# A change to a kernel

A Trainium2 kernel in Tile. Each change is traced through the code before it is run; then its result is given, and at the end why.

## The inputs

From the reference program:

~~~python
D_MODEL = 2048
BATCH = 1
SEQ = 256
DEPTH = 1
CHUNK = 64
Q_BLOCK = 128
FOX_HEADS = 8
FOX_HEAD_DIM = 128
FOX_WIDTH = FOX_HEADS * FOX_HEAD_DIM
CONV_WIDTH = 1024
CONV_K = 3
N_BRANCHES = 2
PLE_DIM = 256
N_GROUPS = 4
EXPERTS_PER_GROUP = 8
N_EXPERTS = N_GROUPS * EXPERTS_PER_GROUP
TOP_K_IN_GROUP = 2
EXPERT_FF = 512
NORM_EPS = 1e-6
IN_COLS = 3 * FOX_WIDTH + FOX_HEADS + 3 * CONV_WIDTH + N_BRANCHES * D_MODEL
kernel_name = "hybrid_fox_shortconv_hiermoe_block"
_drawn_inputs = setup_inputs
def setup_inputs(seed: int = 0) -> dict:
    key = jax.random.key(seed)
    ks = jax.random.split(key, 20)
    f32 = jnp.float32
    D, L = D_MODEL, DEPTH
    nrm = lambda k, shape, fan_in: jax.random.normal(k, shape, f32) * (fan_in ** -0.5)
    gain = lambda k, shape: 1.0 + 0.01 * jax.random.normal(k, shape, f32)
    return {
        "x": jax.random.normal(ks[0], (BATCH, SEQ, D), f32),
        "p": jax.random.normal(ks[1], (DEPTH, BATCH, SEQ, PLE_DIM), f32),
        "g_mix": gain(ks[2], (L, D)),
        "w_in": nrm(ks[3], (L, D, IN_COLS), D),
        "b_f": jax.random.uniform(ks[4], (L, FOX_HEADS), f32, 1.0, 4.0),
        "conv_w": nrm(ks[5], (L, CONV_K, CONV_WIDTH), CONV_K),
        "w_branch_a": nrm(ks[6], (L, FOX_WIDTH, D), FOX_WIDTH),
        "w_branch_b": nrm(ks[7], (L, CONV_WIDTH, D), CONV_WIDTH),
        "w_out": nrm(ks[8], (L, D, D), D),
        "g_ffn": gain(ks[9], (L, D)),
        "w_router_group": nrm(ks[10], (L, D, N_GROUPS), D),
        "b_router_group": 0.01 * jax.random.normal(ks[11], (L, N_GROUPS), f32),
        "w_router_expert": nrm(ks[12], (L, D, N_EXPERTS), D),
        "b_router_expert": 0.01 * jax.random.normal(ks[13], (L, N_EXPERTS), f32),
        "w_gate_up": nrm(ks[14], (L, N_EXPERTS, D, 2 * EXPERT_FF), D),
        "w_down": nrm(ks[15], (L, N_EXPERTS, EXPERT_FF, D), EXPERT_FF),
        "g_ple": gain(ks[16], (L, D)),
        "w_ple_gate": nrm(ks[17], (L, D, D), D),
        "w_ple_proj": nrm(ks[18], (L, PLE_DIM, D), PLE_DIM),
        "g_final": gain(ks[19], (D,)),
    }
def setup_inputs(seed=0):
    import zlib
    import numpy as np
    out = dict(_drawn_inputs(seed))
    spreads = {}
    factors = {'g_mix': 3.024,
     'g_ffn': 4.388,
     'b_router_group': 6.888,
     'b_router_expert': 8.0,
     'g_ple': 8.0,
     'g_final': 5.838}
    for name, (base, spread) in spreads.items():
        noise = np.random.default_rng([zlib.crc32(name.encode()), seed]).standard_normal(out[name].shape)
        drawn = base * np.exp(spread * noise) if base else spread * noise
        out[name] = __import__('jax').numpy.asarray(drawn.astype(out[name].dtype))
    for name, factor in factors.items():
        out[name] = (out[name] * factor).astype(out[name].dtype)
    return out
~~~

## The kernel

This version passes the check below. Parts that the changes do not touch are left out, as marked.

~~~python
from contextlib import ExitStack
import concourse.bass as bass
import concourse.tile as tile
from concourse import mybir
from concourse._compat import with_exitstack
F32 = mybir.dt.float32
FR = mybir.dt.float32r
BF = mybir.dt.bfloat16
I32 = mybir.dt.int32
U32 = mybir.dt.uint32
AF = mybir.ActivationFunctionType
OP = mybir.AluOpType
AX = mybir.AxisListType
P = 128
T = 256
NT = 2
D = 2048
KD = D // P
H = 8
FW = 1024
CW = 1024
NG = 4
EPG = 8
NE = 32
FF = 512
PD = 256
CAP = 32
EPS = 1e-6
BIG = 1024.0
NEG = -1.0e30
LOOK = 3
@with_exitstack
def block_kernel(
    ctx: ExitStack,
    tc: tile.TileContext,
    x, p, g_mix, w_in, b_f, conv_w, w_branch_a, w_branch_b, w_out, g_ffn,
    w_router_group, b_router_group, w_router_expert, b_router_expert,
    w_gate_up, w_down, g_ple, w_ple_gate, w_ple_proj, g_final, out,
):
    nc = tc.nc
    V, S, G, PE, SY = nc.vector, nc.scalar, nc.gpsimd, nc.tensor, nc.sync
    const = ctx.enter_context(tc.tile_pool(name="const", bufs=1))
    small = ctx.enter_context(tc.tile_pool(name="small", bufs=2))
    blocks = ctx.enter_context(tc.tile_pool(name="blocks", bufs=1))
    ev = ctx.enter_context(tc.tile_pool(name="ev", bufs=2))
    psum = ctx.enter_context(tc.tile_pool(name="psum", bufs=4, space=bass.MemoryType.PSUM))
    ctx.enter_context(tc.manual_schedule())
    uid = [0]
    def nm(s):
        uid[0] += 1
        return f"{s}_{uid[0]}"
    def acc():
        return psum.tile([P, 512], F32, name=nm("acc"), tag="acc")
    def tmp():
        return psum.tile([P, 512], F32, name=nm("tmp"), tag="tmp")
    def blk(b, shape, dt=F32):
        return blocks.tile(shape, dt, name=nm(f"b{b}"), tag=f"b{b}")
    xs = [blk(21 + t, [P, D]) for t in range(NT)]
    xr = x.rearrange("o (t p) d -> p (o t) d", p=P)
    def load_x(c):
        for t in range(NT):
            SY.dma_start(out=xs[t][:, c * 512:(c + 1) * 512], in_=xr[:, t, c * 512:(c + 1) * 512])
    load_x(0)
    jp = const.tile([P, P], I32, name="jp")
    G.iota(jp, pattern=[[1, P]], base=0, channel_multiplier=-1)
    ident = const.tile([P, P], F32, name="ident")
    V.tensor_scalar(ident, jp, 0.0, None, op0=OP.is_equal)
    gp = const.tile([72, P], F32, name="gp")
    S.dma_start(out=gp[0:16, :], in_=g_mix.rearrange("o (c p) -> (o c) p", p=P))
    S.dma_start(out=gp[16:32, :], in_=g_ffn.rearrange("o (c p) -> (o c) p", p=P))
    S.dma_start(out=gp[32:48, :], in_=g_ple.rearrange("o (c p) -> (o c) p", p=P))
    S.dma_start(out=gp[48:72, :], in_=conv_w.rearrange("o j (c p) -> (o j c) p", p=P))
    bfb = const.tile([P, H], F32, name="bfb")
    rb = const.tile([P, NG + NE], F32, name="rb")
    wr = const.tile([P, KD, NG + NE], F32, name="wr")
    pTt = const.tile([P, 2, T], F32, name="pTt")
    gps = tmp()
    PE.transpose(gps[:, 0:72], gp, ident[0:72, 0:72])
    gc = const.tile([P, 72], F32, name="gc")
    V.tensor_copy(gc, gps[:, 0:72])
    tri = const.tile([P, P], F32, name="tri")
    V.tensor_scalar(tri, jp, 0.0, None, op0=OP.is_ge)
    ones = const.tile([P, P], F32, name="ones")
    V.memset(ones, 1.0)
    ntri = const.tile([P, T], F32, name="ntri")
    V.tensor_scalar(ntri[:, 0:P], jp, 0.0, -1.0, op0=OP.is_ge, op1=OP.mult)
    V.memset(ntri[:, P:T], -1.0)
    mask = const.tile([P, P], F32, name="mask")
    V.tensor_scalar(mask, jp, 0.0, NEG, op0=OP.is_gt, op1=OP.mult)
    strib = const.tile([P, P], BF, name="strib")
    V.tensor_scalar(strib, jp, 0.0, None, op0=OP.is_gt)
    onesb = const.tile([P, P], BF, name="onesb")
    V.memset(onesb, 1.0)
    iof = const.tile([P, NE], F32, name="iof")
    G.iota(iof, pattern=[[1, NE]], base=0, channel_multiplier=0, allow_small_or_imprecise_dtypes=True)
    iob = const.tile([P, CAP], F32, name="iob")
    V.tensor_scalar(iob, iof[:, 0:CAP], -BIG, None, op0=OP.add)
    LG = const.tile([P, NT, 8], F32, name="LG")
    V.memset(LG, NEG)
    def rms(dst, parts):
        n = parts.shape[-1]
        ms = small.tile([P, NT], F32, name=nm("ms"), tag="ms")
        V.reduce_sum(ms, parts, axis=AX.X)
        V.tensor_scalar(ms, ms, 1.0 / D, EPS, op0=OP.mult, op1=OP.add)
        sq = small.tile([P, NT], F32, name=nm("sq"), tag="sq")
        S.activation(sq, ms, AF.Sqrt)
        V.reciprocal(dst, sq)
        t1 = small.tile([P, NT], F32, name=nm("t1"), tag="t1")
        V.tensor_mul(t1, dst, dst)
        V.tensor_mul(t1, t1, ms)
        V.tensor_scalar(t1, t1, -0.5, 1.5, op0=OP.mult, op1=OP.add)
        V.tensor_mul(dst, dst, t1)
    def split(h, l, src, scale=None):
        if scale is None:
            S.activation(h, src, AF.Copy)
            V.tensor_sub(l, src, h.bitcast(F32))
        else:
            S.activation(h, src, AF.Copy, scale=scale)
            V.scalar_tensor_tensor(l, src, scale, h.bitcast(F32), op0=OP.mult, op1=OP.subtract)
    fillers = []
    def pump(n=1):
        while n > 0 and fillers:
            try:
                next(fillers[0])
                n -= 1
            except StopIteration:
                fillers.pop(0)
    def drain():
        while fillers:
            pump()
    def rotate(lst):
        lst.append(lst.pop(0))
        return lst[-1]
    EARLY = [2, 3, 8, 9, 10, 11, 12, 13]
    free = EARLY + [18, 19, 20, 14, 15, 16, 17, 6, 7, 0, 1]
    def rot_blk(shape):
        return blk(rotate(free), shape)
    def retire(*bs):
        for b in bs:
            free.remove(b)
    class Experts:
        def __init__(self, alloc):
            self.alloc = alloc
            self.q = []
            self.n = 0
        def load_to(self, n):
            while self.n < min(n, 12 * NE):
                e, c = divmod(self.n, 12)
                if c < 8:
                    wt = self.alloc([P, 2, 2 * FF])
                    SY.dma_start(out=wt, in_=w_gate_up[0, e, 2 * c * P:(2 * c + 2) * P, :].rearrange(
                        "(k p) n -> p k n", p=P))
                else:
                    wt = self.alloc([P, D])
                    SY.dma_start(out=wt, in_=w_down[0, e, (c - 8) * P:(c - 7) * P, :])
                self.q.append(wt)
                self.n += 1
        def get(self, n):
            self.load_to(n + 1)
            return self.q.pop(0)
    ex1 = Experts(rot_blk)
    class Gemm:
        def __init__(self, spool, load):
            self.sp = spool
            self.load = load
            self.halves = []
            self.ns = 0
            self.nl = 0
            self.i = 0
            self.cur = {}
        def add(self, src, col, n, ks, acts, evac, before=None):
            cell = {}
            for k in range(0, ks, 2):
                self.halves.append((src, col, n, ks, k, acts, evac, before, cell))
        def load_to(self, j):
            while self.nl < min(j, len(self.halves)):
                src, col, n, ks, k, acts, evac, before, cell = self.halves[self.nl]
                if k % 4 == 0:
                    w = self.load([P, 4, n])
                    SY.dma_start(out=w, in_=src[0, k * P:(k + 4) * P, col:col + n].rearrange(
                        "(k p) n -> p k n", p=P))
                    cell[k] = w
                self.nl += 1
        def split_to(self, j):
            self.load_to(j)
            while self.ns < min(j, len(self.halves)):
                src, col, n, ks, k, acts, evac, before, cell = self.halves[self.ns]
                w = cell[k - k % 4]
                sb = self.sp([P, 2, 2, n])
                split(sb[:, 0], sb[:, 1], w[:, k % 4:k % 4 + 2, :])
                self.cur[self.ns] = sb
                self.ns += 1
        def run(self, upto=None, per=1):
            end = len(self.halves) if upto is None else upto
            while self.i < end:
                i = self.i
                src, col, n, ks, k, acts, evac, before, cell = self.halves[i]
                self.split_to(i + 1)
                if k == 0:
                    if before:
                        before()
                    cell["ps"] = [acc() for _ in range(NT)]
                self.split_to(i + 1 + LOOK)
                sb = self.cur.pop(i)
                for kk in range(2):
                    for t in range(NT):
                        ah, al = acts(k + kk, t)
                        o = cell["ps"][t][:, 0:n]
                        PE.matmul(o, ah, sb[:, 0, kk, :], start=(k + kk == 0), stop=False)
                        PE.matmul(o, ah, sb[:, 1, kk, :], start=False, stop=False)
                        PE.matmul(o, al, sb[:, 0, kk, :], start=False, stop=(k + kk == ks - 1))
                if k + 2 == ks:
                    evac(cell["ps"])
                self.i += 1
                if ks == KD and src is w_out and self.i % 3 == 0:
                    ex1.load_to(min(ex1.n + 1, len(EARLY)))
                pump(per)
    def pairs(h, l):
        return lambda k, t: (h[:, k, t * P:(t + 1) * P], l[:, k, t * P:(t + 1) * P])
    HT_H, HT_L = (0, 1), (2, 3)
    MG = ((4, 5), (6, 7))
    RING = [18, 19, 20]
    SPLIT = [14, 15, 16, 17]
    def ring(shape):
        return blk(rotate(RING), shape)
    def sblk(shape):
        return blk(rotate(SPLIT), shape, FR)
    r1 = const.tile([P, NT], F32, name="r1")
    rq = const.tile([P, NT], F32, name="rq")
    r2 = const.tile([P, NT], F32, name="r2")
    ss1 = const.tile([P, NT, 4], F32, name="ss1")
    ss2 = const.tile([P, NT, 4], F32, name="ss2")
    rps = None
    if True:
        hTh = [blk(b, [P, 8, T], FR) for b in HT_H]
        hTl = [blk(b, [P, 8, T], FR) for b in HT_L]
        def hact(k, t):
            sl = slice(t * P, (t + 1) * P)
            return hTh[k // 8][:, k % 8, sl], hTl[k // 8][:, k % 8, sl]
        g = Gemm(sblk, ring)
        def make_h(c4):
            for c in range(4 * c4, 4 * c4 + 4, 2):
                pv = tmp().rearrange("p (c t) -> p c t", c=2)
                for cc in range(2):
                    for t in range(NT):
                        PE.transpose(pv[:, cc, t * P:(t + 1) * P], xs[t][:, (c + cc) * P:(c + cc + 1) * P], ident)
                for cc in range(2):
                    split(hTh[c // 8][:, c % 8 + cc, :], hTl[c // 8][:, c % 8 + cc, :], pv[:, cc, :], gc[:, c + cc:c + cc + 1])
        qT = blk(4, [P, H, T])
        kT = blk(5, [P, H, T])
        vs = blk(6, [P, NT, FW])
        fs = small.tile([P, NT, H], F32, name="fs", tag="fs", bufs=1)
        ath = blk(8, [P, H, T], FR)
        atl = blk(9, [P, H, T], FR)
        bmh = blk(10, [P, H, T], FR)
        bml = blk(11, [P, H, T], FR)
        def norm1():
            for t in range(NT):
                for c in range(4):
                    jk = ev.tile([P, 512], F32, name=nm("jk"), tag="lg")
                    S.activation(jk, xs[t][:, c * 512:(c + 1) * 512], AF.Square, accum_out=ss1[:, t, c:c + 1])
                    if c % 2:
                        yield
            rms(r1, ss1)
            V.tensor_scalar(rq, r1, float(P) ** -0.5, None, op0=OP.mult)
            yield
        def late_loads():
            G.dma_start(out=bfb, in_=b_f.broadcast_to([P, H]))
            G.dma_start(out=rb[:, 0:NG], in_=b_router_group.broadcast_to([P, NG]))
            G.dma_start(out=rb[:, NG:], in_=b_router_expert.broadcast_to([P, NE]))
            G.dma_start(out=wr[:, :, 0:NG], in_=w_router_group.rearrange("o (k p) c -> p (o k) c", p=P))
            G.dma_start(out=wr[:, :, NG:], in_=w_router_expert.rearrange("o (k p) c -> p (o k) c", p=P))
            G.dma_start(out=psb, in_=p.rearrange("l o (t p) c -> p (l o t) c", p=P))
            yield
            for t in range(NT):
                pt = tmp()
                for c in range(2):
                    PE.transpose(pt[:, c * P:(c + 1) * P], psb[:, t, c * P:(c + 1) * P], ident)
                V.tensor_copy(pTt[:, :, t * P:(t + 1) * P], pt[:, 0:2 * P].rearrange("p (c t) -> p c t", c=2))
                yield
        psb = blk(13, [P, NT, PD])
        fillers.append(norm1())
        fillers.append(late_loads())
        def scaled(dst, ps, r, n=512):
            S.activation(dst[:, 0, :], ps[0][:, 0:n], AF.Copy, scale=r[:, 0:1])
            V.tensor_scalar(dst[:, 1, :], ps[1][:, 0:n], r[:, 1:2], None, op0=OP.mult)
        def qk_evac(dst, j, r):
            def f(ps):
                sbt = blk(12, [P, NT, 512])
                scaled(sbt, ps, r)
                def gen():
                    yield
                    for t in range(NT):
                        pt = tmp().rearrange("p (h t) -> p h t", h=4)
                        for h in range(4):
                            PE.transpose(pt[:, h, :], sbt[:, t, h * P:(h + 1) * P], ident)
                        V.tensor_copy(dst[:, 4 * j:4 * j + 4, t * P:(t + 1) * P], pt)
                        yield
                fillers.append(gen())
            return f
        for j in range(2):
            g.add(w_in, j * 512, 512, KD, hact, qk_evac(qT, j, rq))
        for j in range(2):
            g.add(w_in, FW + j * 512, 512, KD, hact, qk_evac(kT, j, r1))
        def attention():
            z = fs
            ab = small.tile([P, NT, H], F32, name="ab", tag="ab", bufs=1)
            S.activation(ab, z, AF.Abs)
            S.activation(ab, ab, AF.Exp, scale=-1.0)
            S.activation(ab, ab, AF.Ln, bias=1.0)
            lf = small.tile([P, NT, H], F32, name="lf", tag="lf", bufs=1)
            V.scalar_tensor_tensor(lf, z, 0.0, ab, op0=OP.min, op1=OP.subtract)
            yield
            cp = tmp()
            PE.matmul(cp[:, 0:H], tri, lf[:, 0, :], start=True, stop=True)
            PE.matmul(cp[:, H:2 * H], ones, lf[:, 0, :], start=True, stop=False)
            PE.matmul(cp[:, H:2 * H], tri, lf[:, 1, :], start=False, stop=True)
            cs = small.tile([P, NT, H], F32, name="cs", tag="cs", bufs=1)
            V.tensor_copy(cs, cp[:, 0:2 * H].rearrange("p (t h) -> p t h", t=NT))
            yield
            ncB = blk(7, [P, H, T])
            mb = mask[:, None, :].to_broadcast([P, 2, P])
            for h2 in range(0, H, 2):
                pn = tmp().rearrange("p (h t) -> p h t", h=2)
                for h in range(2):
                    PE.matmul(pn[:, h, :], lf[:, 0, h2 + h:h2 + h + 1].to_broadcast([P, P]), ntri,
                              start=True, stop=False)
                    PE.matmul(pn[:, h, P:T], lf[:, 1, h2 + h:h2 + h + 1].to_broadcast([P, P]), ntri[:, 0:P],
                              start=False, stop=True)
                S.activation(ncB[:, h2:h2 + 2, 0:P], pn[:, :, 0:P], AF.Copy)
                V.tensor_add(ncB[:, h2:h2 + 2, P:T], pn[:, :, P:T], mb)
                yield
            def logits(h):
                pl = tmp()
                PE.matmul(pl[:, 0:P], qT[:, h, 0:P], kT[:, h, 0:P], start=True, stop=True)
                PE.matmul(pl[:, P:P + T], qT[:, h, P:T], kT[:, h, :], start=True, stop=True)
                lg = ev.tile([P, 384], F32, name=nm("lg"), tag="lg")
                V.scalar_tensor_tensor(lg[:, 0:P], pl[:, 0:P], cs[:, 0, h:h + 1], ncB[:, h, 0:P],
                                       op0=OP.add, op1=OP.add)
                V.tensor_add(lg[:, 0:P], lg[:, 0:P], mask)
                V.scalar_tensor_tensor(lg[:, P:384], pl[:, P:384], cs[:, 1, h:h + 1], ncB[:, h, :],
                                       op0=OP.add, op1=OP.add)
                m = small.tile([P, 4], F32, name=nm("m"), tag="m")
                V.reduce_max(m[:, 0:1], lg[:, 0:P], axis=AX.X, negate=True)
                V.reduce_max(m[:, 1:2], lg[:, P:384], axis=AX.X, negate=True)
                S.activation(lg[:, 0:P], lg[:, 0:P], AF.Exp, bias=m[:, 0:1], accum_out=m[:, 2:3])
                S.activation(lg[:, P:384], lg[:, P:384], AF.Exp, bias=m[:, 1:2], accum_out=m[:, 3:4])
                V.reciprocal(m[:, 2:4], m[:, 2:4])
                V.tensor_scalar(lg[:, 0:P], lg[:, 0:P], m[:, 2:3], None, op0=OP.mult)
                V.tensor_scalar(lg[:, P:384], lg[:, P:384], m[:, 3:4], None, op0=OP.mult)
                return lg
            def ptrans(lg):
                pt = tmp()
                for i in range(3):
                    PE.transpose(pt[:, i * P:(i + 1) * P], lg[:, i * P:(i + 1) * P], ident)
                ptb = ev.tile([P, 384], F32, name=nm("pt"), tag="pt")
                S.activation(ptb, pt[:, 0:384], AF.Copy)
                return ptb
            def pv(h, ptb):
                po = tmp()
                PE.matmul(po[:, 0:T], vs[:, 0, h * P:(h + 1) * P], ptb[:, 0:T], start=True, stop=False)
                PE.matmul(po[:, P:T], vs[:, 1, h * P:(h + 1) * P], ptb[:, T:384], start=False, stop=True)
                split(ath[:, h, :], atl[:, h, :], po[:, 0:T])
# ... lines 364 to 375 left out
            def f(ps):
                n = 344 if j < 2 else 336
                for t in range(NT):
                    o = vs[:, t, j * 344:j * 344 + n]
                    if t == 0:
                        S.activation(o, ps[t][:, 0:n], AF.Copy, scale=r1[:, t:t + 1])
                    else:
                        V.tensor_scalar(o, ps[t][:, 0:n], r1[:, t:t + 1], None, op0=OP.mult)
                    if j == 2:
                        V.scalar_tensor_tensor(fs[:, t, :], ps[t][:, n:344], r1[:, t:t + 1], bfb,
                                               op0=OP.mult, op1=OP.add)
                if j == 2:
                    fillers.append(attention())
# ... lines 389 to 394 left out
        GA = C0 + CW
        GB = GA + D
        conv = {}
        def u_evac(j):
            def f(ps):
                ub = blk(12, [P, 2, NT, 512])
                scaled(ub[:, 0], ps, r1)
                conv["u"] = ub
            return f
        def cg_evac(j):
            def f(ps):
                us = conv["u"][:, 0]
                for t in range(NT):
                    V.scalar_tensor_tensor(us[:, t, :], ps[t], r1[:, t:t + 1], us[:, t, :],
                                           op0=OP.mult, op1=OP.mult)
                zy = blk(13, [P, 2, 4, T])
                zT, yT = zy[:, 0], zy[:, 1]
                conv["y"] = yT
                def gen():
                    yield
                    for t in range(NT):
                        pt = tmp().rearrange("p (h t) -> p h t", h=4)
                        for h in range(4):
                            PE.transpose(pt[:, h, :], us[:, t, h * P:(h + 1) * P], ident)
                        S.activation(zT[:, :, t * P:(t + 1) * P], pt, AF.Copy)
                        yield
                    for c in range(4):
                        w = [gc[:, 48 + 8 * k + 4 * j + c:49 + 8 * k + 4 * j + c] for k in range(3)]
                        V.tensor_scalar(yT[:, c, :], zT[:, c, :], w[2], None, op0=OP.mult)
                        V.scalar_tensor_tensor(yT[:, c, 1:T], zT[:, c, 0:T - 1], w[1], yT[:, c, 1:T],
                                               op0=OP.mult, op1=OP.add)
                        V.scalar_tensor_tensor(yT[:, c, 2:T], zT[:, c, 0:T - 2], w[0], yT[:, c, 2:T],
                                               op0=OP.mult, op1=OP.add)
                        if c % 2:
                            yield
                fillers.insert(0, gen())
            return f
        def bg_evac(j):
            def f(ps):
                sbt = conv["u"][:, 1]
                scaled(sbt, ps, r1)
                yT = conv["y"]
                def gen():
                    yield
                    for t in range(NT):
                        pt = tmp().rearrange("p (h t) -> p h t", h=4)
                        for h in range(4):
                            PE.transpose(pt[:, h, :], sbt[:, t, h * P:(h + 1) * P], ident)
                        sl = slice(t * P, (t + 1) * P)
                        V.tensor_mul(yT[:, :, sl], pt, yT[:, :, sl])
                        split(bmh[:, 4 * j:4 * j + 4, sl], bml[:, 4 * j:4 * j + 4, sl], yT[:, :, sl])
                        yield
                fillers.insert(0, gen())
# ... lines 448 to 454 left out
        def gate_evac(which):
            def f(ps):
                if which == "a":
                    sig["t"] = blk(12, [P, 2, NT, 512])
                sg = sig["t"][:, "ab".index(which)]
                for t in range(NT):
                    S.activation(sg[:, t, :], ps[t], AF.Sigmoid, scale=r1[:, t:t + 1])
                sig[which] = sg
            return f
        def a_evac(ps):
            sg = sig["a"]
            for t in range(NT):
                V.tensor_mul(sg[:, t, :], ps[t], sg[:, t, :])
        def b_evac(n):
            def f(ps):
                sa, sb_ = sig["a"], sig["b"]
                for t in range(NT):
                    V.tensor_mul(sb_[:, t, :], ps[t], sb_[:, t, :])
                    V.tensor_add(sa[:, t, :], sa[:, t, :], sb_[:, t, :])
                def gen():
                    yield
                    for t in range(NT):
                        pt = tmp().rearrange("p (h t) -> p h t", h=4)
                        for h in range(4):
                            PE.transpose(pt[:, h, :], sa[:, t, h * P:(h + 1) * P], ident)
                        mh, ml = merged[n // 2]
                        c0 = 4 * (n % 2)
                        split(mh[:, c0:c0 + 4, t * P:(t + 1) * P], ml[:, c0:c0 + 4, t * P:(t + 1) * P], pt)
                        yield
                fillers.insert(0, gen())
            return f
        def alloc_merged():
            drain()
            for i, bb in enumerate(MG):
                merged[i] = tuple(blk(b, [P, H, T], FR) for b in bb)
        aact = pairs(ath, atl)
        bact = pairs(bmh, bml)
        for n in range(4):
            g.add(w_in, GA + n * 512, 512, KD, hact, gate_evac("a"))
            g.add(w_in, GB + n * 512, 512, KD, hact, gate_evac("b"))
            g.add(w_branch_a, n * 512, 512, H, aact, a_evac, alloc_merged if n == 0 else None)
            g.add(w_branch_b, n * 512, 512, H, bact, b_evac(n))
        def mact(k, t):
            mh, ml = merged[k // 8]
            return mh[:, k % 8, t * P:(t + 1) * P], ml[:, k % 8, t * P:(t + 1) * P]
        x1g = {}
        def o_evac(n):
            def f(ps):
                sl = slice(n * 512, (n + 1) * 512)
                for t in range(NT):
                    V.tensor_add(xs[t][:, sl], ps[t], xs[t][:, sl])
                for t in range(NT):
                    jk = ev.tile([P, 512], F32, name=nm("jk"), tag="lg")
                    S.activation(jk, xs[t][:, sl], AF.Square, accum_out=ss2[:, t, n:n + 1])
                def gen():
                    nonlocal rps
                    if n == 0:
                        rps = tmp()
                    if n % 2 == 0:
                        x1g["t"] = blk(n // 2, [P, 8, T])
                    xg_ = x1g["t"][:, 4 * (n % 2):4 * (n % 2) + 4, :]
                    if n < 3:
                        yield
                    for t in range(NT):
                        pt = tmp().rearrange("p (h t) -> p h t", h=4)
                        for h in range(4):
                            PE.transpose(pt[:, h, :], xs[t][:, (4 * n + h) * P:(4 * n + h + 1) * P], ident)
                        V.tensor_mul(xg_[:, :, t * P:(t + 1) * P], pt,
                                     gc[:, 16 + 4 * n:20 + 4 * n].unsqueeze(2).to_broadcast([P, 4, P]))
                        yield
                    for h in range(4):
                        k = 4 * n + h
                        PE.matmul(rps[0:NG + NE, 0:T], wr[:, k, :], xg_[:, h, :], start=(k == 0), stop=(k == KD - 1))
                        if h % 2:
                            yield
                fillers.append(gen())
            return f
        for n in range(4):
            g.add(w_out, n * 512, 512, KD, mact, o_evac(n), drain if n == 0 else None)
        for c in range(4):
            g.load_to(2 * c + 1)
            if c < 3:
                load_x(c + 1)
            make_h(c)
            g.split_to(c + 1)
        g.run()
        drain()
        rms(r2, ss2)
        lT = small.tile([NG + NE, T], F32, name="lT", tag="lT", bufs=1)
        V.tensor_copy(lT, rps[0:NG + NE, 0:T])
        pr = tmp()
        for t in range(NT):
            PE.transpose(pr[:, t * 36:(t + 1) * 36], lT[:, t * P:(t + 1) * P], ident[0:36, 0:36])
        LE = small.tile([P, NT, NE], F32, name="LE", tag="LE", bufs=1)
        for t in range(NT):
            V.scalar_tensor_tensor(LG[:, t, 0:NG], pr[:, t * 36:t * 36 + NG], r2[:, t:t + 1], rb[:, 0:NG],
                                   op0=OP.mult, op1=OP.add)
            V.scalar_tensor_tensor(LE[:, t, :], pr[:, t * 36 + NG:(t + 1) * 36], r2[:, t:t + 1], rb[:, NG:],
                                   op0=OP.mult, op1=OP.add)
    gm8 = small.tile([P, NT, 8], F32, name="gm8", tag="gm8", bufs=1)
    gi8 = small.tile([P, NT, 8], U32, name="gi8", tag="gi8", bufs=1)
    for t in range(NT):
        V.max(gm8[:, t, :], LG[:, t, :])
        V.max_index(gi8[:, t, :], gm8[:, t, :], LG[:, t, :])
    gif = small.tile([P, NT, 1], F32, name="gif", tag="gif", bufs=1)
    V.tensor_copy(gif, gi8[:, :, 0:1])
    pen = small.tile([P, NT, NG], F32, name="pen", tag="pen", bufs=1)
    V.tensor_tensor(pen, iof[:, None, 0:NG].to_broadcast([P, NT, NG]), gif.to_broadcast([P, NT, NG]),
                    op=OP.not_equal)
    V.tensor_scalar(pen, pen, NEG, None, op0=OP.mult)
# ... lines 565 to 567 left out
    v8 = small.tile([P, NT, 8], F32, name="v8", tag="v8", bufs=1)
    i8 = small.tile([P, NT, 8], U32, name="i8", tag="i8", bufs=1)
# ... lines 570 to 572 left out
    i2 = small.tile([P, NT, 2], F32, name="i2", tag="i2", bufs=1)
    V.tensor_copy(i2, i8[:, :, 0:2])
    M1 = small.tile([P, NT, NE], F32, name="M1", tag="M1", bufs=1)
    M2 = small.tile([P, NT, NE], F32, name="M2", tag="M2", bufs=1)
    Mb = small.tile([P, NT, NE], BF, name="Mb", tag="Mb", bufs=1)
# ... lines 578 to 585 left out
    pos = const.tile([P, NT, NE], F32, name="pos")
# ... lines 587 to 591 left out
    mx = small.tile([P, 1], F32, name="mx", tag="mx", bufs=1)
    V.reduce_max(mx, cn[:, 0:NE], axis=AX.X)
    ge = small.tile([P, 8], F32, name="ge", tag="ge", bufs=1)
    V.tensor_scalar(ge, iof[:, 0:8], float(CAP), mx[:, 0:1], op0=OP.mult, op1=OP.is_lt)
    nrf = small.tile([P, 1], F32, name="nrf", tag="nrf", bufs=1)
    V.reduce_sum(nrf, ge, axis=AX.X)
    nri = const.tile([P, 1], I32, name="nri")
    V.tensor_copy(nri, nrf)
    iob4 = iob[:, None, :].to_broadcast([P, 4, CAP])
    Wt = const.tile([P, NT, NE], F32, name="Wt")
    def weights():
        gm = small.tile([P, NT], F32, name="gm", tag="gm", bufs=1)
        V.tensor_scalar(gm, gm8[:, :, 0], -1.0, None, op0=OP.mult)
        vm = small.tile([P, NT], F32, name="vm", tag="vm", bufs=1)
        V.tensor_scalar(vm, v8[:, :, 0], -1.0, None, op0=OP.mult)
        sm = small.tile([P, NT, 2], F32, name="sm", tag="sm", bufs=1)
        eg = small.tile([P, NT, 8], F32, name="eg", tag="eg", bufs=1)
        ee = small.tile([P, NT, NE], F32, name="ee", tag="ee", bufs=1)
        pk = small.tile([P, NT, 2], F32, name="pk", tag="pk", bufs=1)
# ... lines 611 to 616 left out
        den = small.tile([P, NT, 1], F32, name="den", tag="den", bufs=1)
        V.reduce_sum(den, pk, axis=AX.X)
        V.reciprocal(den, den)
        V.tensor_tensor(pk, pk, sm[:, :, 0:1].to_broadcast([P, NT, 2]), op=OP.mult)
        V.tensor_tensor(pk, pk, den.to_broadcast([P, NT, 2]), op=OP.mult)
# ... lines 622 to 624 left out
    x2 = [None, None]
    def quad_sel(q):
        SS = ev.tile([P, 2, NT, 4, CAP], F32, name=nm("SS"), tag="lg")
        Sq, Sr = SS[:, 0], SS[:, 1]
        for t in range(NT):
            V.tensor_tensor(Sq[:, t], pos[:, t, 4 * q:4 * q + 4].unsqueeze(2).to_broadcast([P, 4, CAP]), iob4,
                            op=OP.is_equal)
            V.tensor_scalar(Sr[:, t], Sq[:, t], r2[:, t:t + 1], None, op0=OP.mult)
        return Sq, Sr
    def gather(xg, Sr, c4):
        ps = tmp().rearrange("p (c s) -> p c s", c=4)
        for c in range(4):
            k = 4 * c4 + c
            for t in range(NT):
                PE.matmul(ps[:, c, :], xs[t][:, k * P:(k + 1) * P], Sr[:, t].rearrange("p e s -> p (e s)"),
                          start=(t == 0), stop=(t == 1))
        V.tensor_mul(xg[:, 4 * c4:4 * c4 + 4, :], ps,
                     gc[:, 16 + 4 * c4:20 + 4 * c4].unsqueeze(2).to_broadcast([P, 4, P]))
    def quad_wsel(Sq, q):
        SwT = small.tile([P, T], F32, name=nm("SwT"), tag="SwT", bufs=1)
        ps = tmp()
        for t in range(NT):
            Sw = small.tile([P, 4, CAP], F32, name=nm("Sw"), tag="Sw", bufs=1)
            V.tensor_tensor(Sw, Sq[:, t], Wt[:, t, 4 * q:4 * q + 4].unsqueeze(2).to_broadcast([P, 4, CAP]),
                            op=OP.mult)
            PE.transpose(ps[:, t * P:(t + 1) * P], Sw.rearrange("p e s -> p (e s)"), ident)
        V.tensor_copy(SwT, ps[:, 0:T])
        return SwT
    def gate_up(e, i, xg, c, gu, ex):
        wt = ex.get(12 * e + c)
        for kk in range(2):
            k = 2 * c + kk
            wv = wt[:, kk, :].rearrange("p (a b) -> p a b", a=2)
            for j in range(4):
                PE.matmul(gu[32 * j:32 * j + 32, 0:2 * P], xg[:, k, CAP * i:CAP * i + CAP],
                          wv[:, :, P * j:P * j + P], start=(k == 0), stop=(k == KD - 1), tile_position=(0, 32 * j))
    def hidden(gu):
        hh = ev.tile([P, 2, P], F32, name=nm("hh"), tag="pt")
        sg, hT = hh[:, 0], hh[:, 1]
        S.activation(sg, gu[:, 0:P], AF.Sigmoid)
        V.tensor_mul(sg, gu[:, 0:P], sg)
        V.tensor_mul(sg, gu[:, P:2 * P], sg)
        ph = tmp()
        PE.transpose(ph[:, 0:P], sg, ident)
        S.activation(hT, ph[:, 0:P], AF.Copy)
        return hT
    def down(e, i, hT, y4, ex):
        py = acc()
        for f in range(4):
            wt = ex.get(12 * e + 8 + f)
            for c in range(4):
                PE.matmul(py[32 * c:32 * c + 32, :], hT[:, 32 * f:32 * f + 32], wt[:, 512 * c:512 * c + 512],
                          start=(f == 0), stop=(f == 3), tile_position=(0, 32 * c))
        for c in range(4):
            o = y4[CAP * i:CAP * i + CAP, 512 * c:512 * c + 512]
            if c % 2 == 0:
                S.activation(o, py[32 * c:32 * c + 32, :], AF.Copy)
            else:
                V.tensor_copy(o, py[32 * c:32 * c + 32, :])
    def combine(SwT, y4, base):
        for c in range(4):
            sl = slice(512 * c, 512 * c + 512)
            for t in range(NT):
                ps = acc()
                PE.matmul(ps, SwT[:, t * P:(t + 1) * P], y4[:, sl], start=True, stop=True)
                V.tensor_add(x2[t][:, sl], ps, base[t][:, sl])
    ss3 = const.tile([P, NT, 4], F32, name="ss3")
    ss4 = const.tile([P, NT, 4], F32, name="ss4")
    r3 = const.tile([P, NT], F32, name="r3")
    r4 = const.tile([P, NT], F32, name="r4")
    ppl = []
    def ple_proj():
        ws = []
        for c in range(2):
            wt = rot_blk([P, D])
            SY.dma_start(out=wt, in_=w_ple_proj[0, c * P:(c + 1) * P, :])
            ws.append(wt)
        for t in range(NT):
            ppl.append(blk(12 + t, [P, D]))
            for n in range(4):
                ps = acc()
                for c in range(2):
                    PE.matmul(ps, pTt[:, c, t * P:(t + 1) * P], ws[c][:, 512 * n:512 * n + 512],
                              start=(c == 0), stop=(c == 1))
                S.activation(ppl[t][:, 512 * n:512 * n + 512], ps, AF.Copy)
    def experts(ex, first):
        for q in range(8):
# ... lines 712 to 715 left out
            for i in range(4):
# ... lines 717 to 729 left out
                hT = hidden(gu)
                if first and q == 0 and i == 0:
                    weights()
                if i == 0:
                    SwT = quad_wsel(Sq, q)
                if first and q == 7 and i == 1:
                    ple_proj()
                down(e, i, hT, y4, ex)
            if first and q == 0:
                x2[:] = [blk(t, [P, D]) for t in range(NT)]
                combine(SwT, y4, xs)
            else:
                combine(SwT, y4, x2)
    experts(ex1, True)
    gfb = blk(6, [P, D])
    S.dma_start(out=gfb, in_=g_final.rearrange("(o d) -> o d", o=1).broadcast_to([P, D]))
    xT = {}
    def xact(k, t):
        xh, xl = xT[k // 8]
        return xh[:, k % 8, t * P:(t + 1) * P], xl[:, k % 8, t * P:(t + 1) * P]
    PG = [2, 3, 8, 9, 10, 11, 7]
    g2 = Gemm(sblk, lambda sh: blk(rotate(PG), sh))
    def p_evac(n):
        def f(ps):
            sl = slice(512 * n, 512 * n + 512)
            for t in range(NT):
                sg = ev.tile([P, 512], F32, name=nm("sgp"), tag="lg")
                S.activation(sg, ps[t], AF.Sigmoid, scale=r3[:, t:t + 1])
                V.tensor_mul(sg, sg, ppl[t][:, sl])
                V.tensor_add(x2[t][:, sl], x2[t][:, sl], sg)
                S.activation(sg, x2[t][:, sl], AF.Square, accum_out=ss4[:, t, n:n + 1])
        return f
    for n in range(4):
        g2.add(w_ple_gate, n * 512, 512, KD, xact, p_evac(n))
    g2.load_to(2 * len(PG))
    g2.split_to(LOOK + 1)
    nr = nc.values_load(nri[0:1, 0:1], min_val=1, max_val=8)
    with tc.For_i(1, nr, 1):
        V.tensor_scalar(pos, pos, -float(CAP), None, op0=OP.add)
        experts(Experts(ring), False)
    PG += RING
    for i in range(2):
        xT[i] = (blk(4 + i, [P, 8, T], FR), blk(21 + i, [P, 8, T], FR))
    def ple_in(c4):
        for t in range(NT):
            sl = slice(c4 * 512, (c4 + 1) * 512)
            jk = ev.tile([P, 512], F32, name=nm("jk"), tag="lg")
            S.activation(jk, x2[t][:, sl], AF.Square, accum_out=ss3[:, t, c4:c4 + 1])
        for c in range(4 * c4, 4 * c4 + 4, 2):
            pv = tmp().rearrange("p (c t) -> p c t", c=2)
            for cc in range(2):
                for t in range(NT):
                    PE.transpose(pv[:, cc, t * P:(t + 1) * P], x2[t][:, (c + cc) * P:(c + cc + 1) * P], ident)
            for cc in range(2):
                xh, xl = xT[(c + cc) // 8]
                split(xh[:, (c + cc) % 8, :], xl[:, (c + cc) % 8, :], pv[:, cc, :], gc[:, 32 + c + cc:33 + c + cc])
    for c4 in range(4):
        ple_in(c4)
    rms(r3, ss3)
    g2.run()
    rms(r4, ss4)
    orr = out.rearrange("o (t p) d -> p (o t) d", p=P)
    for t in range(NT):
        for h in range(2):
            sl = slice(h * 1024, (h + 1) * 1024)
            V.scalar_tensor_tensor(x2[t][:, sl], x2[t][:, sl], r4[:, t:t + 1], gfb[:, sl], op0=OP.mult, op1=OP.mult)
            SY.dma_start(out=orr[:, t, sl], in_=x2[t][:, sl])
_INS = ["x", "p", "g_mix", "w_in", "b_f", "conv_w", "w_branch_a", "w_branch_b", "w_out", "g_ffn",
        "w_router_group", "b_router_group", "w_router_expert", "b_router_expert",
        "w_gate_up", "w_down", "g_ple", "w_ple_gate", "w_ple_proj", "g_final"]
def kernel(**inputs):
    import numpy as _np
# ... lines 802 to 804 left out
    from concourse.bass_utils import run_bass_kernel_spmd as _run
    nc = _bacc.Bacc("TRN2", target_bir_lowering=False, num_devices=1)
    arrays, args = {}, []
    for name in _INS:
        a = _np.ascontiguousarray(inputs[name])
        arrays[f"in_{name}_dram"] = a
        args.append(nc.dram_tensor(f"in_{name}_dram", a.shape, _mybir.dt.from_np(a.dtype), kind="ExternalInput").ap())
    args.append(nc.dram_tensor("out_0_dram", (1, T, D), _mybir.dt.float32, kind="ExternalOutput").ap())
# ... lines 813 to 817 left out
~~~

## The check

Each version is built for the chip and then run in the instruction-level simulator with its race detector on. The run must end, and the outputs must be finite and agree with the reference within bounds. A version can fail by a data race, a semaphore race, a deadlock, NaN or inf, wrong values, a read of memory that it has not written, or a refusal by the build. The simulator fills memory that was never written with NaN and refuses most reads of bytes that still belong to an earlier tile. Tile gives a tile its slot at its first write; tiles of one tag take their slots in the order in which the code first writes them, while other ready work may be reordered; a deadlock over slots is found when the kernel is built.

## Change 1, to the kernel above

~~~diff
--- before.py
+++ after.py
@@ -43,6 +43,7 @@
     small = ctx.enter_context(tc.tile_pool(name="small", bufs=2))
     blocks = ctx.enter_context(tc.tile_pool(name="blocks", bufs=1))
     ev = ctx.enter_context(tc.tile_pool(name="ev", bufs=2))
+    dram = ctx.enter_context(tc.tile_pool(name="dram", bufs=1, space=bass.MemoryType.DRAM))
     psum = ctx.enter_context(tc.tile_pool(name="psum", bufs=4, space=bass.MemoryType.PSUM))
     ctx.enter_context(tc.manual_schedule())
     uid = [0]
@@ -60,16 +61,16 @@
     def load_x(c):
         for t in range(NT):
             SY.dma_start(out=xs[t][:, c * 512:(c + 1) * 512], in_=xr[:, t, c * 512:(c + 1) * 512])
+    gp = const.tile([72, P], F32, name="gp")
+    SY.dma_start(out=gp[0:16, :], in_=g_mix.rearrange("o (c p) -> (o c) p", p=P))
+    S.dma_start(out=gp[16:32, :], in_=g_ffn.rearrange("o (c p) -> (o c) p", p=P))
+    S.dma_start(out=gp[32:48, :], in_=g_ple.rearrange("o (c p) -> (o c) p", p=P))
+    S.dma_start(out=gp[48:72, :], in_=conv_w.rearrange("o j (c p) -> (o j c) p", p=P))
     load_x(0)
     jp = const.tile([P, P], I32, name="jp")
     G.iota(jp, pattern=[[1, P]], base=0, channel_multiplier=-1)
     ident = const.tile([P, P], F32, name="ident")
     V.tensor_scalar(ident, jp, 0.0, None, op0=OP.is_equal)
-    gp = const.tile([72, P], F32, name="gp")
-    S.dma_start(out=gp[0:16, :], in_=g_mix.rearrange("o (c p) -> (o c) p", p=P))
-    S.dma_start(out=gp[16:32, :], in_=g_ffn.rearrange("o (c p) -> (o c) p", p=P))
-    S.dma_start(out=gp[32:48, :], in_=g_ple.rearrange("o (c p) -> (o c) p", p=P))
-    S.dma_start(out=gp[48:72, :], in_=conv_w.rearrange("o j (c p) -> (o j c) p", p=P))
     bfb = const.tile([P, H], F32, name="bfb")
     rb = const.tile([P, NG + NE], F32, name="rb")
     wr = const.tile([P, KD, NG + NE], F32, name="wr")
@@ -131,8 +132,8 @@
     def rotate(lst):
         lst.append(lst.pop(0))
         return lst[-1]
-    EARLY = [2, 3, 8, 9, 10, 11, 12, 13]
-    free = EARLY + [18, 19, 20, 14, 15, 16, 17, 6, 7, 0, 1]
+    EARLY = [1, 2, 3, 8, 9, 10, 11, 12, 13, 20]
+    free = EARLY + [18, 19, 14, 15, 16, 17, 6, 7, 0]
     def rot_blk(shape):
         return blk(rotate(free), shape)
     def retire(*bs):
@@ -212,7 +213,9 @@
                 if k + 2 == ks:
                     evac(cell["ps"])
                 self.i += 1
-                if ks == KD and src is w_out and self.i % 3 == 0:
+                if src is w_out and 20 in RING and self.nl >= len(self.halves) - 26:
+                    RING.remove(20)
+                if src is w_out and self.i % 3 == 0:
                     ex1.load_to(min(ex1.n + 1, len(EARLY)))
                 pump(per)
     def pairs(h, l):
@@ -265,12 +268,14 @@
             V.tensor_scalar(rq, r1, float(P) ** -0.5, None, op0=OP.mult)
             yield
         def late_loads():
-            G.dma_start(out=bfb, in_=b_f.broadcast_to([P, H]))
-            G.dma_start(out=rb[:, 0:NG], in_=b_router_group.broadcast_to([P, NG]))
-            G.dma_start(out=rb[:, NG:], in_=b_router_expert.broadcast_to([P, NE]))
-            G.dma_start(out=wr[:, :, 0:NG], in_=w_router_group.rearrange("o (k p) c -> p (o k) c", p=P))
-            G.dma_start(out=wr[:, :, NG:], in_=w_router_expert.rearrange("o (k p) c -> p (o k) c", p=P))
-            G.dma_start(out=psb, in_=p.rearrange("l o (t p) c -> p (l o t) c", p=P))
+            for _ in range(6):
+                yield
+            SY.dma_start(out=bfb, in_=b_f.broadcast_to([P, H]))
+            SY.dma_start(out=rb[:, 0:NG], in_=b_router_group.broadcast_to([P, NG]))
+            SY.dma_start(out=rb[:, NG:], in_=b_router_expert.broadcast_to([P, NE]))
+            SY.dma_start(out=wr[:, :, 0:NG], in_=w_router_group.rearrange("o (k p) c -> p (o k) c", p=P))
+            SY.dma_start(out=wr[:, :, NG:], in_=w_router_expert.rearrange("o (k p) c -> p (o k) c", p=P))
+            SY.dma_start(out=psb, in_=p.rearrange("l o (t p) c -> p (l o t) c", p=P))
             yield
             for t in range(NT):
                 pt = tmp()
@@ -305,8 +310,11 @@
         def attention():
             z = fs
             ab = small.tile([P, NT, H], F32, name="ab", tag="ab", bufs=1)
-            S.activation(ab, z, AF.Abs)
+            V.tensor_scalar(ab, z, -1.0, None, op0=OP.mult)
+            V.tensor_tensor(ab, ab, z, op=OP.max)
+            yield
             S.activation(ab, ab, AF.Exp, scale=-1.0)
+            yield
             S.activation(ab, ab, AF.Ln, bias=1.0)
             lf = small.tile([P, NT, H], F32, name="lf", tag="lf", bufs=1)
             V.scalar_tensor_tensor(lf, z, 0.0, ab, op0=OP.min, op1=OP.subtract)
@@ -319,16 +327,20 @@
             V.tensor_copy(cs, cp[:, 0:2 * H].rearrange("p (t h) -> p t h", t=NT))
             yield
             ncB = blk(7, [P, H, T])
-            mb = mask[:, None, :].to_broadcast([P, 2, P])
-            for h2 in range(0, H, 2):
-                pn = tmp().rearrange("p (h t) -> p h t", h=2)
-                for h in range(2):
-                    PE.matmul(pn[:, h, :], lf[:, 0, h2 + h:h2 + h + 1].to_broadcast([P, P]), ntri,
-                              start=True, stop=False)
-                    PE.matmul(pn[:, h, P:T], lf[:, 1, h2 + h:h2 + h + 1].to_broadcast([P, P]), ntri[:, 0:P],
-                              start=False, stop=True)
-                S.activation(ncB[:, h2:h2 + 2, 0:P], pn[:, :, 0:P], AF.Copy)
-                V.tensor_add(ncB[:, h2:h2 + 2, P:T], pn[:, :, P:T], mb)
+            crow = dram.tile([H, T], F32, name="crow")
+            ct = tmp()
+            PE.matmul(ct[0:H, 0:T], lf[:, 0, :], ntri, start=True, stop=False)
+            PE.matmul(ct[0:H, P:T], lf[:, 1, :], ntri[:, 0:P], start=False, stop=True)
+            cts = small.tile([H, T], F32, name="cts", tag="cts", bufs=1)
+            V.tensor_copy(cts, ct[0:H, 0:T])
+            SY.dma_start(out=crow, in_=cts)
+            SY.dma_start(out=ncB, in_=crow.rearrange("h t -> (h t)").rearrange("(o n) -> o n", o=1).broadcast_to(
+                [P, H * T]).rearrange("p (h t) -> p h t", h=H))
+            for _ in range(4):
+                yield
+            for h4 in range(0, H, 4):
+                V.tensor_add(ncB[:, h4:h4 + 4, P:T], ncB[:, h4:h4 + 4, P:T],
+                             mask[:, None, :].to_broadcast([P, 4, P]))
                 yield
             def logits(h):
                 pl = tmp()
@@ -510,9 +522,8 @@
                     nonlocal rps
                     if n == 0:
                         rps = tmp()
-                    if n % 2 == 0:
-                        x1g["t"] = blk(n // 2, [P, 8, T])
-                    xg_ = x1g["t"][:, 4 * (n % 2):4 * (n % 2) + 4, :]
+                        x1g["t"] = blk(0, [P, 2, 4, T])
+                    xg_ = x1g["t"][:, n % 2]
                     if n < 3:
                         yield
                     for t in range(NT):
@@ -530,13 +541,17 @@
                 fillers.append(gen())
             return f
         for n in range(4):
-            g.add(w_out, n * 512, 512, KD, mact, o_evac(n), drain if n == 0 else None)
+            g.add(w_out, n * 512, 512, KD, mact, o_evac(n))
         for c in range(4):
             g.load_to(2 * c + 1)
             if c < 3:
                 load_x(c + 1)
             make_h(c)
-            g.split_to(c + 1)
+            if c:
+                g.run(2 * c - 1, 0)
+        pump(3)
+        g.run(6, 0)
+        pump(3)
         g.run()
         drain()
         rms(r2, ss2)
@@ -669,18 +684,18 @@
         S.activation(hT, ph[:, 0:P], AF.Copy)
         return hT
     def down(e, i, hT, y4, ex):
-        py = acc()
+        py = [acc(), acc()]
         for f in range(4):
             wt = ex.get(12 * e + 8 + f)
             for c in range(4):
-                PE.matmul(py[32 * c:32 * c + 32, :], hT[:, 32 * f:32 * f + 32], wt[:, 512 * c:512 * c + 512],
+                PE.matmul(py[c % 2][32 * c:32 * c + 32, :], hT[:, 32 * f:32 * f + 32], wt[:, 512 * c:512 * c + 512],
                           start=(f == 0), stop=(f == 3), tile_position=(0, 32 * c))
         for c in range(4):
             o = y4[CAP * i:CAP * i + CAP, 512 * c:512 * c + 512]
             if c % 2 == 0:
-                S.activation(o, py[32 * c:32 * c + 32, :], AF.Copy)
+                S.activation(o, py[0][32 * c:32 * c + 32, :], AF.Copy)
             else:
-                V.tensor_copy(o, py[32 * c:32 * c + 32, :])
+                V.tensor_copy(o, py[1][32 * c:32 * c + 32, :])
     def combine(SwT, y4, base):
         for c in range(4):
             sl = slice(512 * c, 512 * c + 512)
@@ -751,17 +766,27 @@
     g2 = Gemm(sblk, lambda sh: blk(rotate(PG), sh))
     def p_evac(n):
         def f(ps):
+            if n == 0:
+                drain()
             sl = slice(512 * n, 512 * n + 512)
+            sgs = []
             for t in range(NT):
                 sg = ev.tile([P, 512], F32, name=nm("sgp"), tag="lg")
                 S.activation(sg, ps[t], AF.Sigmoid, scale=r3[:, t:t + 1])
-                V.tensor_mul(sg, sg, ppl[t][:, sl])
-                V.tensor_add(x2[t][:, sl], x2[t][:, sl], sg)
-                S.activation(sg, x2[t][:, sl], AF.Square, accum_out=ss4[:, t, n:n + 1])
+                sgs.append(sg)
+            if n == 3:
+                dum = small.tile([P, 1], F32, name="dum", tag="dum", bufs=1)
+                S.activation(dum, ss3[:, 0, 0:1], AF.Sqrt)
+            for t in range(NT):
+                V.tensor_mul(sgs[t], sgs[t], ppl[t][:, sl])
+                V.tensor_add(x2[t][:, sl], x2[t][:, sl], sgs[t])
+                S.activation(sgs[t], x2[t][:, sl], AF.Square, accum_out=ss4[:, t, n:n + 1])
+            for t in range(NT):
+                V.tensor_mul(x2[t][:, sl], x2[t][:, sl], gfb[:, sl])
         return f
     for n in range(4):
         g2.add(w_ple_gate, n * 512, 512, KD, xact, p_evac(n))
-    g2.load_to(2 * len(PG))
+    g2.load_to(8)
     g2.split_to(LOOK + 1)
     nr = nc.values_load(nri[0:1, 0:1], min_val=1, max_val=8)
     with tc.For_i(1, nr, 1):
@@ -771,10 +796,6 @@
     for i in range(2):
         xT[i] = (blk(4 + i, [P, 8, T], FR), blk(21 + i, [P, 8, T], FR))
     def ple_in(c4):
-        for t in range(NT):
-            sl = slice(c4 * 512, (c4 + 1) * 512)
-            jk = ev.tile([P, 512], F32, name=nm("jk"), tag="lg")
-            S.activation(jk, x2[t][:, sl], AF.Square, accum_out=ss3[:, t, c4:c4 + 1])
         for c in range(4 * c4, 4 * c4 + 4, 2):
             pv = tmp().rearrange("p (c t) -> p c t", c=2)
             for cc in range(2):
@@ -783,16 +804,30 @@
             for cc in range(2):
                 xh, xl = xT[(c + cc) // 8]
                 split(xh[:, (c + cc) % 8, :], xl[:, (c + cc) % 8, :], pv[:, cc, :], gc[:, 32 + c + cc:33 + c + cc])
+    def norm3():
+        for c4 in range(4):
+            for t in range(NT):
+                sl = slice(c4 * 512, (c4 + 1) * 512)
+                jk = ev.tile([P, 512], F32, name=nm("jk"), tag="lg")
+                S.activation(jk, x2[t][:, sl], AF.Square, accum_out=ss3[:, t, c4:c4 + 1])
+                yield
+        rms(r3, ss3)
+        yield
+    fillers.append(norm3())
     for c4 in range(4):
         ple_in(c4)
-    rms(r3, ss3)
+        if c4:
+            g2.run(2 * c4, 2 if c4 < 3 else 1)
     g2.run()
     rms(r4, ss4)
     orr = out.rearrange("o (t p) d -> p (o t) d", p=P)
-    for t in range(NT):
-        for h in range(2):
-            sl = slice(h * 1024, (h + 1) * 1024)
-            V.scalar_tensor_tensor(x2[t][:, sl], x2[t][:, sl], r4[:, t:t + 1], gfb[:, sl], op0=OP.mult, op1=OP.mult)
+    for h in range(4):
+        for t in range(NT):
+            sl = slice(h * 512, (h + 1) * 512)
+            if t == 0:
+                S.activation(x2[t][:, sl], x2[t][:, sl], AF.Copy, scale=r4[:, t:t + 1])
+            else:
+                V.tensor_scalar(x2[t][:, sl], x2[t][:, sl], r4[:, t:t + 1], None, op0=OP.mult)
             SY.dma_start(out=orr[:, t, sl], in_=x2[t][:, sl])
 _INS = ["x", "p", "g_mix", "w_in", "b_f", "conv_w", "w_branch_a", "w_branch_b", "w_out", "g_ffn",
         "w_router_group", "b_router_group", "w_router_expert", "b_router_expert",
~~~

### Trace

1. The hunks, in order.
- A DRAM pool `dram` is added.
- The `gp` loads move ahead of `load_x(0)`, with one of them on SY.
- `EARLY` gains blocks 1 and 20, and `free` is reordered (still 19 entries).
- `RING.remove(20)` happens during `w_out`.
- `late_loads` gains 6 yields and uses SY.
- Attention computes |z| on V. `ncB` (b7) is filled through `cts` and DRAM `crow`.
- `x1g` becomes one b0 tile `[P,2,4,T]`.
- `drain` before `w_out` is dropped. The first GEMM halves run between `make_h` calls with `per=0`.
- `down` uses two `acc` banks.
- `p_evac`, `norm3` and the final scaling are reordered; `g2.load_to(8)` replaces 14.
Lines left out in attention, experts, weights and kernel are not guessed at.

2. Early GEMM. Does any half read an `hT` column not yet made? At c=1, `g.run(1, 0)` runs half 0, k=0,1. At c=2, halves 1 and 2 reach k=5, with k 0..11 made. At c=3, halves 3 and 4 reach k=9. `split_to(i + 1 + LOOK)` holds halves i..i+3, which is four SPLIT blocks, and half i-1 is already emitted. Weight tiles are loaded at most two ahead of their splits, within the three RING blocks. Closed.

3. Is `rq` written before the first `qk_evac`, at i=7? `norm1` has 5 yields. The two `pump(3)` calls give 6 steps: five of `norm1`, the fifth emitting `rms` and `rq`, then the first of `late_loads`. This precedes i=6. Closed.

4. Is b12 still read when `qk_evac` takes it again? At i=6 `late_loads` takes its yield 2, at i=7 yield 3, at i=10 yield 6, at i=11 its loads, and at i=12 and 13 its transposes. At i=14 it ends and gen0 reaches its first bare yield. At i=15 `evac` precedes `pump(per)`, so `sbt = blk(12, ...)` for q1 is written in the code before gen0's transposes of the old `sbt` (i=15 and i=16). The slot must wait for later code.

5. Does that wait close a cycle? Blocked are S at the first `scaled` write, then V at the second. PE still has half 15, the t=0 transposes, half 16 and the t=1 transposes to issue. Half 16 was split by `split_to` at i=13, before the block. Its two `acc` banks are those of q0, evacuated at i=7. The two `pt` tiles fit four `tmp` slots, since the `late_loads` copies were emitted earlier. The old `sbt` was written at i=7. PE therefore reaches the t=1 transposes without S or V, b12 is released, and the writes proceed. No cycle in the engine orders. For gen1, i=17, 18 and 19 come before i=23. The residual risk is a builder that cannot look past the write.

6. `late_loads` readers: `bfb` is first read at half 55, after i=11. `psb` in b13 is read by i=13, far before `zy`. `wr` and `rb` are read in and after `w_out`. Closed.

7. Attention. max(-z, z) equals |z|. `ct[0:H, 0:T]` is lf0 transposed times `ntri`, and the second matmul adds lf1 over P:T with `start=False`. That gives the old sums, one row per head. Who orders the DRAM read after the write? `crow` is a pool tile, so the dependency is tracked. The Trainium skill's DMA page says two DMAs on one queue are not ordered and a completion semaphore is needed; Tile supplies that wait. `ncB` gets the flat (h t) row on every partition, and then the mask on P:T, as before. SY waits only on earlier work. Closed.

8. Merged readiness without `drain`. Halves number 16+16+24+48+96=200 before `w_out`. `b_evac(3)` inserts its generator at the front at i=199 and takes the first yield there; its splits are emitted at i=200 and 201. They fill k=12..15, first read at half 206. Generators from before `alloc_merged`, attention among them, have ended by its `drain` at the latest; those of `b_evac(0)` to `b_evac(2)`, inserted at i=127, 151 and 175, end through the pump after each half. Closed.

9. Block 20. At i=200, 201 and 202, `nl` is 204, 205 and 206; 206 >= 232-26, so 20 leaves RING after i=202. Two ring blocks suffice, since each tile covers two halves and is split before its successor's successor loads. Early loads come at 201, 204, ..., 228; the tenth takes b20, long split. Block 1's `hTh[1]` has no read after the gates. b12's `sa` reads are emitted by i=201; its load comes later.

10. RING stays at `[18, 19]` in `Experts(ring)`. `get` calls `load_to(n + 1)`, one tile at a time, consumed before the next `get`. Any deeper look-ahead would lie in the omitted experts lines. `PG += RING` simply lacks 20. Blocks 0 and 1 are cyclic neighbours in `free`, their first uses at tiles 18 and 0 finishing within the first quad's 48; retirement itself is unseen.

11. `x1g`: generator n=2 reuses half 0 of the same tile after generator n=0's matmuls, since fillers run in sequence. The write-after-read is tracked. `rps` keeps its own bank.

12. `down`: each 32-partition output matches `tile_position=(0, 32 * c)`; even c are read by S from `py[0]`, odd by V from `py[1]`. By the Trainium skill's PSUM page two engines collide on bank × quadrant; these separate banks do not. Three of four `acc` banks with `gu`. Closed.

13. PLE end. `norm3` needs 9 steps: `run(2,2)` and `run(4,2)` give 8, `run(6,1)` emits `rms`, and `drain()` at n=0 guards `r3`. x2's squares and transposes precede its first change at i=7. Two `sgs` fill the two `lg` slots with no third tile between. Square reads x2 before the `gfb` multiply, then r4 scales: the same product. `dum` reads written `ss3`.

14. Space: blocks 23×8192=188416; printed const about 10592; ev 4096+3072=7168; printed small about 4896; new `cts` 1024 and `dum` 32. Sum 212128 against about 208 KiB = 212992. It fits by about 700 bytes among printed tiles; omitted lines could add some.

15. The riskiest access is b12 in step 4, which step 5 closes through PE's independence from the blocked writes. The narrow space sum and the two-block ring remain as lesser doubts. No certain fault was found, so the forecast is a pass.

Verdict before the run: it passes the check (chance of passing: 69 in 100).

### Result

The version passed the check.

## Why change 1 passed

A near version deadlocked:

~~~text
DeadlockException: Deadlock detected!
Tile b12_69_514 (needed by I-515, InstActivation from kernel.py::290) is waiting for a slot of tag 'b12' of pool 'blocks' (bufs=1); all of that tag's slots are held by b12_45_357.
Tile b18_81_612 (needed by I-613, InstDMACopy from kernel.py::181) is waiting for a slot of tag 'b18' of pool 'blocks' (bufs=1); all of that tag's slots are held by b18_67_497.
If the tiles on a line above must be live at the same time, raise bufs= for their tag or give some of them another tag.
  line 845, in kernel: with _tile.TileContext(nc) as tc:
~~~

From that version to this one:

~~~diff
--- before.py
+++ after.py
@@ -549,5 +549,8 @@
             make_h(c)
             if c:
-                g.run(2 * c, 0)
+                g.run(2 * c - 1, 0)
+        pump(3)
+        g.run(6, 0)
+        pump(3)
         g.run()
         drain()
~~~

The easiest place to break is the single slot of `b12`. `qk_evac` takes `blk(12, ...)` anew at i=15, while the transposes that read the old `sbt` wait in `fillers`.

In this version the two `pump(3)` calls advance `norm1` by five steps and `late_loads` by one before i=6. `late_loads` then ends at i=14 and the first generator takes its bare yield there. Its transposes are emitted at i=15 and i=16. Before the blocked `S.activation` of `scaled`, `split_to(i + 1 + LOOK)` at i=15 has already split halves up to 18, so PE can pass half 16 and free `b12`.

The near version goes to half 6 with no pump. `norm1` takes i=6 to 10, `late_loads` i=11 to 19, so the transposes come at i=21 and 22. PE must first run half 19, whose split stands on S behind the blocked activation. That closes the cycle. The message fits: an `InstActivation` waits for `b12_69_514`, held by `b12_45_357`. The `b18` DMA likely is the weight tile of halves 24 and 25, waiting for the tile of halves 18 and 19. The rule, one slot per tag held until its readers are done, comes from the message and code. Not run: that version also emits the i=7 `scaled` before `rq` is written.

On a chip. No chip run of this version is shown, and a pass in the simulator leaves that open.

The trace in hindsight. The forecast was right. Steps 4 and 5 decided it: the order of fillers against the second `blk(12, ...)`, and half 16 already split at i=13. On recount, i=14 for the bare yield, i=15 and i=16 for the transposes, and the 212128 byte sum all hold. The result settles step 5's doubt whether the builder looks past the blocked write, and shows the whole build fits, so step 14's about 700 spare bytes were enough. Step 12's "with gu" and the retirement in step 10 rest on left-out lines, as do the 24 and 48 halves in step 8.

To carry over. When a change moves generator work between GEMM halves, count the half at which the last reader of a one-slot tile is emitted, and check that every PE half before it already has its split issued ahead of the write that waits for the slot.
